# A change to a kernel

A Trainium2 kernel in raw Bass. Each change is traced through the code before it is run; then its result is given, and at the end why.

## The inputs

From the reference program:

~~~python
D_MODEL = 1024
BATCH = 1
SEQ = 512
DEPTH = 1
DEC_BATCH = 8
DEC_SEQ = 1
PAST_LEN = 4096
PAGE_SIZE = 128
CHUNK = 128
A_HEADS = 8
A_HEAD_DIM = D_MODEL // A_HEADS
A_WIDTH = A_HEADS * A_HEAD_DIM
B_HEAD_DIM = 64
B_HEADS = D_MODEL // B_HEAD_DIM
B_WIDTH = B_HEADS * B_HEAD_DIM
W_LORA = 64
A_LORA = 64
G_LORA = 128
SHIFT_WIDTH = 3 * B_WIDTH + W_LORA + A_LORA + G_LORA
OFF_U = 0
OFF_V = A_WIDTH
OFF_SHIFT = 2 * A_WIDTH
OFF_GATE_A = OFF_SHIFT + SHIFT_WIDTH
OFF_GATE_B = OFF_GATE_A + D_MODEL
IN_COLS = OFF_GATE_B + D_MODEL
N_GROUPS = 4
EXPERTS_PER_GROUP = 8
N_EXPERTS = N_GROUPS * EXPERTS_PER_GROUP
TOP_K = 2
D_EXPERT = 256
RMS_EPS = 1e-6
LN_EPS = 1e-5
GN_EPS = 64e-5
kernel_name = 'hybrid_sgu_rwkv7_hmoe_step'
~~~

The reference program's inputs, by name, type and shape:

~~~text
x_prompt: float32 [1, 512, 1024]
x_sample: float32 [8, 1, 1024]
state_wkv: float32 [1, 8, 16, 64, 64]
state_shift: float32 [1, 8, 3328]
norm_mix_w: float32 [1, 1024]
w_in: float32 [1, 1024, 7424]
sgu_ln_w: float32 [1, 8, 128]
sgu_ln_b: float32 [1, 8, 128]
sgu_w_s: float32 [1, 8, 128, 128]
sgu_b: float32 [1, 8, 128]
rwkv_mu: float32 [1, 3328]
w_lora_up: float32 [1, 64, 1024]
w_bias: float32 [1, 1024]
a_lora_up: float32 [1, 64, 1024]
a_bias: float32 [1, 1024]
g_lora_up: float32 [1, 128, 1024]
k_k: float32 [1, 1024]
k_a: float32 [1, 1024]
r_k: float32 [1, 16, 64]
lnx_w: float32 [1, 16, 64]
lnx_b: float32 [1, 16, 64]
proj_a: float32 [1, 1024, 1024]
proj_b: float32 [1, 1024, 1024]
w_out: float32 [1, 1024, 1024]
norm_ffn_w: float32 [1, 1024]
router_group: float32 [1, 1024, 4]
router_group_bias: float32 [1, 4]
router_expert: float32 [1, 1024, 32]
router_expert_bias: float32 [1, 32]
moe_w_gate: float32 [1, 32, 1024, 256]
moe_w_up: float32 [1, 32, 1024, 256]
moe_w_down: float32 [1, 32, 256, 1024]
norm_final_w: float32 [1024]
~~~

## The kernel

This version passes the check below. Parts that the changes do not touch are left out, as marked.

~~~python
import math
from contextlib import ExitStack
import concourse.bass as bass
from concourse import mybir
F32 = mybir.dt.float32
I32 = mybir.dt.int32
ALU = mybir.AluOpType
ACT = mybir.ActivationFunctionType
AX = mybir.AxisListType
P = 128
D = 1024
NK = D // P
TP = 512
TS = 8
T = TP + TS
TH = T // 2
NT = TP // P
HD = 64
NP = D // P
CH = 64
NC = TP // CH
G = 2
GP = NP // G
# ... lines 24 to 31 left out
NG = 4
# ... lines 33 to 43 left out
class Steps:
    def __init__(self, eng, sem, base=0):
        self.eng, self.sem, self.n, self.base = eng, sem, 0, base
    def did(self, ins):
        ins.then_inc(self.sem, 1)
        self.n += 1
    def wait(self):
        self.eng.wait_ge(self.sem, self.base + self.n)
# ... lines 52 to 61 left out
        step.did(eng.scalar_tensor_tensor(out=t, in0=t, scalar=-0.5, in1=x, op0=ALU.mult, op1=ALU.mult))
        step.wait()
        step.did(eng.scalar_tensor_tensor(out=y, in0=t, scalar=1.5, in1=y, op0=ALU.add, op1=ALU.mult))
# ... lines 65 to 67 left out
def split(ap):
    return ap.rearrange("p (a t) -> p a t", a=2)
def vec(m, name):
    start, rows = VEC[name]
    return m.vecs[:, start:start + rows]
def open_phase(nc):
    ctx, sems = ExitStack(), []
    def sem(name):
        sems.append(nc.alloc_semaphore(name))
        return sems[-1]
    def close():
        nc.clear_and_free_semaphores(sems)
        nc.all_engine_barrier()
# ... lines 81 to 94 stand in the diff
    step.did(eng.memset(m.causal[:, :], 1.0))
    select(m.ident[:, :], ALU.not_equal, 0, [[-1, P]], 1, 1.0)
    step.wait()
    eng.sem_inc(s_ident, 1)
    step.wait()
    step.did(eng.memset(m.headones[0:HD, 0:HD], 1.0))
    step.did(eng.memset(m.headones[HD:P, HD:P], 1.0))
    select(m.below[:, :], ALU.is_gt, 0, [[1, P]], -1, 0.0)
    for half in range(2):
        rows = m.causal[HD * half:HD * (half + 1), :]
        select(rows[:, 0:CH], ALU.is_gt, 0, [[1, CH]], -1, 0.0)
        select(rows[:, CH:P], ALU.is_ge, 0, [[1, CH]], -1, 0.0)
    for n, b in enumerate((1,) + LEVELS):
        odd = wide[:, n, :].rearrange("p (a two b) -> p a two b", two=2, b=b)[:, :, 1, :]
        step.wait()
        step.did(eng.memset(odd, 1.0))
# ... lines 111 to 124 stand in the diff
    ctx, sb, ps, sem = open_phase(nc)
    with ctx:
        x = sb("x_tok", [P, NT + 1, D])
        sq = sb("x_sq", [P, D])
        rows = sb("vec_rows", [P, P])
        shift_rows = sb("shift_rows", [TS, SHIFT])
        ms = sb("x_ms", [P, NT + 1])
# ... lines 132 to 138 stand in the diff
        s_x = [sem(f"t_x{j}") for j in range(NT + 1)]
        s_vec, s_shift, s_sq, s_ms, s_rstd, s_scaled, s_xt, s_xe, s_zero = \
            (sem("t_" + n) for n in ("vec", "shift", "sq", "ms", "rstd", "scaled", "xt", "xe", "zero"))
        s_vt, s_ve, s_st, s_se = (sem("t_" + n) for n in ("vt", "ve", "st", "se"))
        s_ident, s_const = sem("t_ident"), sem("t_const")
# ... lines 144 to 150 stand in the diff
                eng.dma_start(x[:, j, :], a["x_prompt"][0, j * P:(j + 1) * P, :]).then_inc(s_x[j], 16)
            eng.dma_start(x[0:TS, NT, :], a["x_sample"][:, 0, :]).then_inc(s_x[NT], 16)
        @block.scalar
        def _(eng):
            for name, (start, n) in VEC.items():
                ap = m.flat[name]
                eng.dma_start(rows[start:start + n, :], ap.rearrange("(r c) -> r c", c=P)).then_inc(s_vec, 16)
            eng.dma_start(shift_rows[:, :], a["state_shift"][0]).then_inc(s_shift, 16)
            eng.wait_ge(s_zero, 1)
            for j in range(NT + 1):
                n = P if j < NT else TS
                eng.wait_ge(s_x[j], 16)
# ... lines 163 to 166 left out
        def _(eng):
# ... lines 168 to 170 left out
            eng.wait_ge(s_st, 1)
# ... lines 172 to 175 left out
            rsqrt(eng, Steps(eng, s_rstd), rstd[:, :], ms[:, :], half[:, :])
# ... lines 177 to 180 left out
            for j in range(NT + 1):
                n = P if j < NT else TS
                for h in range(2):
                    eng.wait_ge(s_xt, 2 * j + h + 1)
                    w = vec(m, "norm_mix_w")[:, 4 * h:4 * h + 4].unsqueeze(2).to_broadcast([P, 4, n])
# ... lines 186 to 188 left out
        def _(eng):
            eng.wait_ge(s_ident, 1)
            eng.wait_ge(s_vec, 16 * len(VEC))
            eng.transpose(psv[:, 0:NVEC], rows[0:NVEC, :], m.ident[0:NVEC, 0:NVEC]).then_inc(s_vt, 1)
            eng.wait_ge(s_shift, 16)
            for c in range(NSH):
                last = eng.transpose(pss[:, c * TS:(c + 1) * TS], shift_rows[:, c * P:(c + 1) * P], m.ident[0:TS, 0:TS])
            last.then_inc(s_st, 1)
            for j in range(NT + 1):
                n = P if j < NT else TS
                eng.wait_ge(s_scaled, j + 1)
                for h in range(2):
                    if j >= 2:
                        eng.wait_ge(s_xe, 2 * (j - 2) + h + 1)
                    for k in range(4):
                        kk = 4 * h + k
                        last = eng.transpose(psx[:, 2 * (j % 2) + h, k * n:(k + 1) * n], x[0:n, j, kk * P:(kk + 1) * P],
                                             m.ident[0:n, 0:n])
# ... lines 207 to 211 left out
    step.did(eng.scalar_tensor_tensor(out=out, in0=diff[:, :], scalar=mu, in1=cols[:, 1:T + 1],
                                      op0=ALU.mult, op1=ALU.add))
# ... lines 214 to 222 left out
def phase_lora_inputs(nc, m, a):
    ctx, sb, ps, sem = open_phase(nc)
    with ctx:
# ... lines 226 to 234 left out
        s_w = [sem("l_w0"), sem("l_w1")]
# ... lines 236 to 238 left out
        def _(eng):
            for n in range(2):
                at = OFF_SHIFT + 3 * D + n * P
                eng.dma_start(w[:, n], w_cols(a["w_in"], slice(at, at + P))).then_inc(s_w[n], 16)
# ... lines 243 to 249 left out
        def _(eng):
            for n in range(2):
                eng.wait_ge(s_w[n], 16)
                project(eng, psp[:, n], w[:, n], m.xT).then_inc(s_p, 1)
            eng.wait_ge(s_wm, 1)
            for h in range(NP):
                last = eng.transpose(psw[:, h // 4, (h % 4) * P:(h % 4 + 1) * P], ws[:, h, :], m.ident[:, :])
# ... lines 257 to 260 left out
        def _(eng):
            for n in range(2):
                eng.wait_ge(s_p, n + 1)
                eng.activation(split(cols[:, n, 1:T + 1]), halves(psp[:, n]), ACT.Copy).then_inc(s_e, 1)
            eng.wait_ge(s_xs, 1)
            eng.activation(m.lora_in[0:HD, :], xs[0:HD, 0, :], ACT.Tanh)
            eng.activation(m.lora_in[HD:P, :], xs[HD:P, 0, :], ACT.Copy)
# ... lines 268 to 270 left out
        def _(eng):
            step = Steps(eng, s_step)
# ... lines 273 to 290 left out
def phase_rkv(nc, m, a):
    ctx, sb, ps, sem = open_phase(nc)
    with ctx:
# ... lines 294 to 304 left out
        carry = sb("rk_carry", [P, NC, CH + 1])
# ... lines 306 to 308 left out
        s_w = [sem("r_w0"), sem("r_w1")]
# ... lines 310 to 317 left out
        def _(eng):
            def load(slot, pair):
                for j in range(3):
                    eng.dma_start(w[:, slot, j], w_cols(a["w_in"], bass.ds(pair * P + (OFF_SHIFT + j * D), P)))\
                       .then_inc(s_w[slot], 16)
                eng.dma_start(lw[0:HD, slot, :], a["w_lora_up"][0, :, bass.ds(pair * P, P)]).then_inc(s_w[slot], 16)
                eng.dma_start(lw[HD:P, slot, :], a["a_lora_up"][0, :, bass.ds(pair * P, P)]).then_inc(s_w[slot], 16)
# ... lines 325 to 331 left out
        def _(eng):
            with eng.Fori(0, NP // 2) as i:
                for h in range(2):
# ... lines 335 to 344 left out
                    eng.wait_ge(s_w[h], i * 80 + 80)
# ... lines 346 to 363 left out
        def _(eng):
            eng.sem_inc(s_cols, 2)
            with eng.Fori(0, NP // 2) as i:
                for h in range(2):
                    def copy_cols(j):
                        eng.wait_ge(s_proj, i * 6 + (3 * h + j + 1))
                        eng.wait_ge(used[j], i * 2 + h + 1)
                        eng.activation(split(cols[j][:, 1:T + 1]), halves(psp[(3 * h + j) % 2]), ACT.Copy).then_inc(s_cols, 1)
# ... lines 372 to 389 left out
        def _(eng):
            step = Steps(eng, s_step)
            for c in cols:
                step.did(eng.memset(c[:, 0:1], 0.0))
            step.did(eng.memset(m.cum[:, :, :].rearrange("p n (c t) -> p n c t", t=CH + 1)[:, :, :, 0:1], 0.0))
# ... lines 395 to 401 left out
            with eng.Fori(0, NP // 2) as i:
                body = Steps(eng, s_step, i * RKV_STEPS + first)
                for h in range(2):
# ... lines 405 to 417 left out
                    body.did(eng.tensor_scalar(at(m.cum).rearrange("p (c t) -> p c t", t=CH + 1)[:, :, 1:CH + 1],
                                               tw[:, 0:TP].rearrange("p (c t) -> p c t", t=CH),
# ... lines 420 to 453 left out
def phase_chunks(nc, m, a):
    ctx, sb, ps, sem = open_phase(nc)
    with ctx:
        pi = sb("ck_pi", [P, NP, CH])
        L = sb("ck_L", [P, NP, 2, P])
        bk = sb("ck_bk", [P, NP, P])
        bkt = sb("ck_bkt", [P, NP, P])
        wv = sb("ck_wv", [P, NP, 2, HD])
        mbs = [sb(f"ck_mb{n}", [P, NP, P]) for n in range(2)]
        nb = sb("ck_nb", [P, NP, CH])
        a1 = sb("ck_a1", [P, NP, CH])
        X = sb("ck_X", [P, NP, CH])
        Z = sb("ck_Z", [P, NP, CH])
        W = sb("ck_W", [P, NP, CH])
        rh = sb("ck_rh", [P, NP, HD])
        st = sb("ck_st", [P, NP, HD])
        sh = m.lora_in[0:3 * NSH, 0:3 * P].rearrange("r (n c) -> r n c", n=3)
        sto = bkt[0:HD]
        bank = [[ps(f"ck_b{g}{n}", [P, 512]) for n in range(4)] for g in range(G)]
        s_step, s_zero, s_px, s_pi, s_ar, s_bk, s_fin, s_sto, s_out = \
            (sem("k_" + n) for n in ("step", "zero", "px", "pi", "ar", "bk", "fin", "sto", "out"))
# ... lines 475 to 487 stand in the diff
        def b4(ap):
            return ap[:, 0:GP * P].rearrange("p (n c) -> p n c", c=P)
        def b64(ap, at=0):
            return ap[:, at:at + GP * HD].rearrange("p (n c) -> p n c", c=HD)
        lo, hi = slice(0, HD), slice(HD, P)
        def own_blocks(eng, out, weights, moving, g):
            for n in range(GP):
                p = g * GP + n
# ... lines 496 to 501 stand in the diff
            return m.cum[:, :, c * (CH + 1) + first:c * (CH + 1) + last]
        def a_r_rows(eng, c, rows, which):
            at = tokens(c)
            eng.tensor_tensor(L[rows, :, which, 0:CH], m.kk[rows, :, at], running(c, 0, CH)[rows], ALU.mult).then_inc(s_ar, 1)
            eng.tensor_tensor(L[rows, :, which, CH:P], m.r[rows, :, at], running(c, 1, CH + 1)[rows], ALU.mult)\
               .then_inc(s_ar, 1)
        def b_k_rows(eng, c, rows):
            at = tokens(c)
            others = hi if rows == lo else lo
            eng.tensor_tensor(bk[rows, :, rows], m.br[rows, :, at], pi[rows, :, :], ALU.mult).then_inc(s_bk, 1)
            eng.tensor_tensor(bk[rows, :, others], m.k[rows, :, at], pi[rows, :, :], ALU.mult).then_inc(s_bk, 1)
        @block.tensor
        def _(eng):
            def scores(c, g):
                b = bank[g]
                eng.wait_ge(s_ar, c * 4 + 4)
                eng.wait_ge(s_bk, c * 4 + 4)
                if c:
                    eng.wait_ge(s_rh_e[g], 2 * c)
                    eng.wait_ge(s_w_e[g], c * NL)
                for n in range(GP):
                    p = g * GP + n
                    for rows, which in ((lo, 0), (hi, 1)):
                        eng.matmul(b4(b[0])[rows, n, :], bk[rows, p, rows], L[rows, p, which, :], start=True, stop=True)
                    for rows, others, which in ((lo, hi, 0), (hi, lo, 1)):
                        last = eng.matmul(b4(b[1])[others, n, :], bk[rows, p, others], L[rows, p, which, :],
                                          start=True, stop=True)
                last.then_inc(s_eo[g], 1)
            def turn_n(c, g):
                eng.wait_ge(s_nb[g], c + 1)
                eng.wait_ge(s_mb[g], c + 1)
                for n in range(GP):
                    for rows in (lo, hi):
                        last = eng.matmul(b64(bank[g][0])[rows, n, :], nb[rows, g * GP + n, :], m.ident[rows, rows],
                                          start=True, stop=True)
                last.then_inc(s_nt[g], 1)
            def turn_bk_v(c, g):
                b = bank[g]
                if c:
                    eng.wait_ge(s_st[g], c)
                    eng.wait_ge(s_y_e[g], c)
                elif g == 1:
                    eng.wait_ge(s_sh_e, 1)
                    eng.wait_ge(s_sv_e, 1)
# ... lines 546 to 556 stand in the diff
                    if lv == 0:
                        eng.wait_ge(s_a1[g], c + 1)
# ... lines 559 to 576 stand in the diff
                for n in range(GP):
                    p = g * GP + n
                    eng.matmul(b64(b[0])[lo, n, :], L[:, p, 0, 0:CH], wv[:, p, 0, :], start=True, stop=True)
                    eng.matmul(b64(b[0])[hi, n, :], L[:, p, 1, 0:CH], wv[:, p, 1, :], start=True, stop=True)
                for n in range(GP):
                    p = g * GP + n
                    eng.matmul(b64(b[0], GP * HD)[lo, n, :], wv[:, p, 0, :], L[:, p, 0, CH:P], start=True, stop=True)
                    last = eng.matmul(b64(b[0], GP * HD)[hi, n, :], wv[:, p, 1, :], L[:, p, 1, CH:P], start=True, stop=True)
# ... lines 585 to 591 stand in the diff
                eng.wait_ge(s_u_e[g], c * 2 + 2)
                for n in range(GP):
                    p = g * GP + n
                    eng.matmul(b64(b[2])[lo, n, :], bkt[:, p, 0:HD], wv[:, p, 0, :], start=True, stop=True)
                    last = eng.matmul(b64(b[2])[hi, n, :], bkt[:, p, HD:P], wv[:, p, 1, :], start=True, stop=True)
                last.then_inc(s_s[g], 1)
                mb = mbs[c % 2]
                for n in range(GP):
                    p = g * GP + n
                    eng.matmul(b64(b[3])[lo, n, :], wv[lo, p, 0, :], mb[lo, p, CH:P], start=True, stop=True)
                    last = eng.matmul(b64(b[3])[hi, n, :], wv[hi, p, 1, :], mb[hi, p, CH:P], start=True, stop=True)
                last.then_inc(s_y[g], 1)
            for n in range(3):
                last = eng.transpose(bank[1][2][0:3 * NSH, n * P:(n + 1) * P],
                                     m.shift_last[:, 3 * n:3 * n + 3, :].rearrange("p t c -> p (t c)"), m.ident[:, :])
# ... lines 607 to 610 left out
            for n in range(6):
                for rows in (lo, hi):
                    last = eng.matmul(bank[1][3][rows, n * HD:(n + 1) * HD],
                                      W[rows, n, :], m.ident[rows, rows], start=True, stop=True)
            last.then_inc(s_sv, 1)
            for c in range(NC):
                for g in range(G):
                    turn_n(c, g)
                for g in range(G):
# ... lines 620 to 622 left out
                for g in range(G):
                    old_state(c, g)
                for lv in range(2, NL):
                    level(c, lv)
                if c + 1 < NC:
                    scores(c + 1, 0)
                for g in range(G):
# ... lines 630 to 632 left out
                for g in range(G):
                    new_state(c, g)
            for g in range(G):
                eng.wait_ge(s_st[g], NC)
                for n in range(GP):
                    last = eng.transpose(b4(bank[g][2])[0:HD, n, :], st[:, g * GP + n, :], m.ident[:, :])
                last.then_inc(s_fin, 1)
        @block.scalar
        def _(eng):
            def exponentials(c):
                eng.wait_ge(s_bk, c * 4)
                eng.activation(pi[:, :, :], running(c, 1, CH + 1), ACT.Exp, scale=-1.0).then_inc(s_pi, 1)
                eng.wait_ge(s_pi, c + 1)
                eng.activation(running(c, 0, CH + 1), running(c, 0, CH + 1), ACT.Exp).then_inc(s_px, 1)
            exponentials(0)
            eng.activation(W[:, 1, :].rearrange("p (b n) -> p b n", b=TS), m.lw_sample[:, :, :].rearrange("p n b -> p b n"),
                           ACT.Exp).then_inc(s_lw, 1)
            for n, t in ((0, m.r), (2, m.k), (3, m.v), (4, m.kk), (5, m.br)):
                eng.activation(W[:, n, :].rearrange("p (b n) -> p b n", b=TS), t[:, :, TP:T].rearrange("p n b -> p b n"),
                               ACT.Copy).then_inc(s_lw, 1)
            eng.wait_ge(s_sh, 1)
            eng.activation(sh[:, :, :], bank[1][2][0:3 * NSH, 0:3 * P].rearrange("r (n c) -> r n c", n=3), ACT.Copy)\
               .then_inc(s_sh_e, 1)
            eng.wait_ge(s_sv, 1)
            eng.activation(m.sv[:, :, :], bank[1][3][:, 0:6 * HD].rearrange("p (n j) -> p n j", n=6), ACT.Copy)\
               .then_inc(s_sv_e, 1)
            for c in range(NC):
                for g in range(G):
                    eng.wait_ge(s_nt[g], c + 1)
                    eng.activation(a1[:, grp(g), :], b64(bank[g][0]), ACT.Copy).then_inc(s_a1[g], 1)
                for g in range(G):
                    if c:
                        eng.wait_ge(s_st[g], c)
                        eng.wait_ge(s_y[g], c)
                        eng.activation(wv[lo, grp(g), 0, :], st[lo, grp(g), :], ACT.Copy).then_inc(s_s0[g], 1)
                for g in range(G):
                    b = bank[g]
                    eng.wait_ge(s_tb[g], c + 1)
                    eng.activation(bkt[:, grp(g), :], b4(b[2]), ACT.Copy).then_inc(s_tb_e[g], 1)
                    eng.activation(wv[hi, grp(g), 0, :], b64(b[3])[hi], ACT.Copy).then_inc(s_tb_e[g], 1)
# ... lines 673 to 683 stand in the diff
                        for g in range(G):
                            eng.wait_ge(s_rhs[g], c + 1)
                            eng.activation(rh[:, grp(g), :], b64(bank[g][0]), ACT.Copy).then_inc(s_rh_e[g], 1)
                            eng.activation(m.r[:, grp(g), tokens(c)], b64(bank[g][0], GP * HD), ACT.Copy).then_inc(s_rh_e[g], 1)
                for g in range(G):
                    eng.wait_ge(s_u[g], c + 1)
                    eng.activation(wv[lo, grp(g), 0, :], b64(bank[g][2])[lo], ACT.Copy).then_inc(s_u_e[g], 1)
            for g in range(G):
                eng.wait_ge(s_fin, g + 1)
                eng.activation(sto[:, grp(g), :], b4(bank[g][2])[0:HD], ACT.Copy).then_inc(s_sto, 1)
        @block.vector
        def _(eng):
            step = Steps(eng, s_step)
            def masked_n(c, g):
                eng.wait_ge(s_eo[g], c + 1)
                eng.tensor_tensor(mbs[c % 2][:, grp(g), :], b4(bank[g][0]),
                                  m.causal[:, :].unsqueeze(1).to_broadcast([P, GP, P]), ALU.mult).then_inc(s_mb[g], 1)
            def masked_k(c, g, rows, which):
                mask = m.causal[:, :].unsqueeze(1).to_broadcast([P, GP, P])
                eng.wait_ge(s_eo[g], c + 1)
                eng.tensor_tensor(L[rows, grp(g), which, :], b4(bank[g][1])[rows], mask[rows], ALU.mult).then_inc(s_lk[g], 1)
            def corrected(c, g):
                eng.wait_ge(s_u[g], c + 1)
                eng.tensor_copy(wv[hi, grp(g), 1, :], b64(bank[g][2])[hi]).then_inc(s_u_e[g], 1)
            def new_state(c, g):
                eng.wait_ge(s_s[g], c + 1)
                if c:
                    eng.wait_ge(s_s0[g], c * 2 + 2)
                step.did(eng.tensor_tensor(st[:, grp(g), :], b64(bank[g][2]), st[:, grp(g), :], ALU.add))
                step.wait()
                eng.tensor_tensor(st[:, grp(g), :], st[:, grp(g), :],
                                  running(c, CH, CH + 1)[:, grp(g), :].to_broadcast([P, GP, HD]), ALU.mult).then_inc(s_st[g], 1)
                y = m.r[:, grp(g), tokens(c)]
                eng.wait_ge(s_y[g], c + 1)
                eng.wait_ge(s_rh_e[g], c * 2 + 2)
                eng.tensor_tensor(y, b64(bank[g][3]), y, ALU.add).then_inc(s_y_e[g], 1)
            eng.wait_ge(s_pi, 1)
            b_k_rows(eng, 0, lo)
            eng.wait_ge(s_px, 1)
            a_r_rows(eng, 0, lo, 0)
            a_r_rows(eng, 0, hi, 1)
            for g in range(G):
                masked_n(0, g)
            for g in range(G):
                masked_k(0, g, hi, 0)
                masked_k(0, g, lo, 1)
# ... lines 730 to 738 stand in the diff
                    for g in range(G):
                        eng.wait_ge(s_w[g], c * NL + lv + 1)
                        eng.tensor_tensor(W[:, grp(g), :], b64(bank[g][1]),
                                          m.levels[:, lv + 1, :].unsqueeze(1).to_broadcast([P, GP, CH]), ALU.mult)\
                           .then_inc(s_w_e[g], 1)
                    if lv == 2 and c + 1 < NC:
                        eng.wait_ge(s_px, c + 2)
                        eng.wait_ge(s_rhs[0], c + 1)
                        eng.wait_ge(s_rhs[1], c + 1)
                        a_r_rows(eng, c + 1, lo, 0)
                if c + 1 < NC:
                    masked_n(c + 1, 0)
                    masked_k(c + 1, 0, hi, 0)
                for g in range(G):
                    corrected(c, g)
                if c + 1 < NC:
                    masked_k(c + 1, 0, lo, 1)
                    masked_n(c + 1, 1)
                for g in range(G):
                    new_state(c, g)
                if c + 1 < NC:
                    masked_k(c + 1, 1, hi, 0)
                    masked_k(c + 1, 1, lo, 1)
        @block.gpsimd
        def _(eng):
            def with_diagonal(c, g):
                eng.wait_ge(s_mb[g], c + 1)
                eng.tensor_tensor(nb[:, grp(g), :], mbs[c % 2][:, grp(g), 0:CH],
                                  m.ident2[:, :].unsqueeze(1).to_broadcast([P, GP, CH]), ALU.add).then_inc(s_nb[g], 1)
                eng.wait_ge(s_nb[g], c + 1)
                if c:
                    eng.wait_ge(s_u[g], c)
                eng.tensor_tensor(X[:, grp(g), :], nb[:, grp(g), :],
                                  m.levels[:, 0, :].unsqueeze(1).to_broadcast([P, GP, CH]), ALU.mult).then_inc(s_x1[g], 1)
            eng.memset(st[:, :, :], 0.0).then_inc(s_zero, 1)
            eng.memset(wv[:, :, :, :], 0.0).then_inc(s_zero, 1)
            eng.wait_ge(s_zero, 2)
            for g in range(G):
                eng.sem_inc(s_s0[g], 2)
            eng.wait_ge(s_pi, 1)
            b_k_rows(eng, 0, hi)
            for g in range(G):
                with_diagonal(0, g)
            for c in range(NC - 1):
                eng.wait_ge(s_pi, c + 2)
                eng.wait_ge(s_tb[0], c + 1)
                eng.wait_ge(s_tb[1], c + 1)
                for rows in (lo, hi):
                    b_k_rows(eng, c + 1, rows)
                eng.wait_ge(s_px, c + 2)
                eng.wait_ge(s_rhs[0], c + 1)
                eng.wait_ge(s_rhs[1], c + 1)
                a_r_rows(eng, c + 1, hi, 1)
                for g in range(G):
                    with_diagonal(c + 1, g)
                eng.wait_ge(s_x1[1], c + 2)
                for g in range(G):
                    eng.wait_ge(s_st[g], c + 1)
                    eng.wait_ge(s_y[g], c + 1)
                    eng.tensor_copy(wv[hi, grp(g), 1, :], st[hi, grp(g), :]).then_inc(s_s0[g], 1)
        @block.sync
        def _(eng):
# ... lines 801 to 808 left out
            eng.wait_ge(s_sto, G)
# ... lines 810 to 812 left out
def phase_gating(nc, m, a):
    ctx, sb, ps, sem = open_phase(nc)
    with ctx:
# ... lines 816 to 823 left out
        st = sb("uv_st", [P, NT + 1, 6])
# ... lines 825 to 857 left out
        def _(eng):
# ... lines 859 to 862 left out
            def turn_v(h):
                eng.wait_ge(s_gv, h + 2)
                eng.wait_ge(s_ve, h + 1)
                for c in range(NT):
                    eng.transpose(pst[:, c * P:(c + 1) * P], gv[:, c * P:(c + 1) * P], m.ident[:, :])
                eng.transpose(psx[0:TS, 0:P], gv[:, TP:T], m.ident[:, :]).then_inc(s_t, 1)
# ... lines 869 to 871 left out
            def spatial(h):
# ... lines 873 to 876 left out
                eng.transpose(psw[:, 0:TS], vn[0:TS, NT, :], m.ident[0:TS, 0:TS]).then_inc(s_sp, 1)
# ... lines 878 to 899 left out
        def _(eng):
# ... lines 901 to 905 left out
            with eng.Fori(0, NP // 2) as i:
                body = Steps(eng, s_step, i * GATING_STEPS)
                for x in range(2):
# ... lines 909 to 911 left out
                    for c in range(NT + 1):
                        n = P if c < NT else TS
                        src = pst[:, c * P:(c + 1) * P] if c < NT else psx[0:TS, 0:P]
                        body.did(eng.bn_stats(st[0:n, c, :], src))
                    body.wait()
                    eng.memset(pause[:, :], 0.0)
                    for c in range(NT + 1):
                        n = P if c < NT else TS
                        body.did(eng.bn_aggr(mv[0:n, c, :], st[0:n, c, :]))
# ... lines 921 to 934 left out
                    body.did(eng.tensor_tensor(vn[:, 0:NT, :], vn[:, 0:NT, :],
                                               lnw[:, hs].unsqueeze(1).to_broadcast([P, NT, P]), ALU.mult))
# ... lines 937 to 939 left out
                    eng.tensor_tensor(vn[:, 0:NT, :], vn[:, 0:NT, :],
                                      lnb[:, hs].unsqueeze(1).to_broadcast([P, NT, P]), ALU.add).then_inc(s_vn, 1)
# ... lines 942 to 944 left out
                    body.did(eng.tensor_tensor(gate[:, 0:TP].rearrange("p (c t) -> p c t", t=P),
                                               pss[:, :].rearrange("p (c t) -> p c t", t=P),
                                               sbias[:, hs].unsqueeze(1).to_broadcast([P, NT, P]), ALU.add))
# ... lines 948 to 959 left out
def phase_merge(nc, m, a):
    ctx, sb, ps, sem = open_phase(nc)
    with ctx:
# ... lines 963 to 989 left out
        over_i = lambda x: x.unsqueeze(1).to_broadcast(full)
        over_j = lambda x: x.unsqueeze(2).to_broadcast(full)
        y_sample = m.r[:, :, TP:T]
        lo, hi = slice(0, HD), slice(HD, P)
# ... lines 994 to 1018 left out
        def _(eng):
# ... lines 1020 to 1025 left out
            for n in range(2 * NP):
# ... lines 1027 to 1038 left out
                if n == 5:
                    eng.wait_ge(s_ys, 1)
                    for rows in (lo, hi):
                        last = eng.matmul(psn[0][rows, 0:HD], ys[rows, :], m.ident[rows, rows], start=True, stop=True)
# ... lines 1043 to 1062 left out
        def _(eng):
            for n in range(2 * NP):
# ... lines 1065 to 1073 left out
                for p in pairs(n):
                    eng.wait_ge(s_l, p + 1)
                    eng.activation(split(og[:, p, :]), halves(psl), ACT.Copy).then_inc(s_og, 1)
# ... lines 1077 to 1092 left out
        def _(eng):
            step = Steps(eng, s_step)
# ... lines 1095 to 1097 left out
            def state(c):
# ... lines 1099 to 1102 left out
                if c == 1:
                    do(eng.tensor_reduce(sa[:, :], T1, AX.X, ALU.add))
                if c == 2:
                    do(eng.tensor_tensor(T1, m.S[:, :, :], over_i(wr[:, :]), ALU.mult))
                if c == 3:
                    do(eng.tensor_reduce(ys[:, :], T1, AX.X, ALU.add))
                if c == 4:
                    step.did(eng.tensor_tensor(dots[:, 0, :], b, r, ALU.mult))
                    do(eng.tensor_tensor(dots[:, 1, :], k, r, ALU.mult))
                    do(eng.tensor_reduce(dot[:, :], dots[:, :, :], AX.X, ALU.add))
# ... lines 1113 to 1124 left out
            for n in range(2 * NP):
# ... lines 1126 to 1140 left out
                if n == 7:
# ... lines 1142 to 1145 left out
                    do(eng.tensor_tensor(y_sample, y_sample, vec(m, "lnx_w").unsqueeze(2).to_broadcast(row), ALU.mult))
                    do(eng.tensor_tensor(y_sample, y_sample, m.bonus[:, :, TP:T], ALU.add))
                    do(eng.tensor_tensor(y_sample, y_sample, vec(m, "lnx_b").unsqueeze(2).to_broadcast(row), ALU.add))
# ... lines 1149 to 1170 left out
        def _(eng):
            eng.wait_ge(s_ybs, 1)
            step = Steps(eng, s_pool)
# ... lines 1174 to 1190 left out
def phase_tail(nc, m, a):
    ctx, sb, ps, sem = open_phase(nc)
    NTT = NT + 1
    NL = NG + NE
    with ctx:
# ... lines 1196 to 1275 left out
        s_x = [sem(f"o_in{j}") for j in range(NTT)]
        s_tok = [sem(f"o_tok{j}") for j in range(NTT)]
        s_keep = [sem(f"o_keep{j}") for j in range(NTT)]
        (s_w, s_o, s_os, s_lo, s_x2, s_sq, s_ms, s_xn, s_t1, s_t2, s_ts, s_te, s_te2, s_tes, s_r, s_lg, s_rts, s_zero,
         s_step) = (sem("o_" + n) for n in ("w", "o", "os", "lo", "x2", "sq", "ms", "xn", "t1", "t2", "ts", "te", "te2",
                                            "tes", "r", "lg", "rts", "zero", "step"))
        s_io, s_mb, s_rank, s_slot, s_tot, s_listed, s_need, s_over, s_listed_x, s_d, s_e, s_exp, s_passes = \
            (sem("g_" + n) for n in ("io", "mb", "rank", "slot", "tot", "listed", "need", "over", "listed_x", "d", "e",
                                     "exp", "passes"))
        s_in = [sem(f"e_x{n}") for n in range(2)]
        s_y = [sem(f"e_y{n}") for n in range(2)]
# ... lines 1287 to 1306 left out
        def _(eng):
            eng.dma_start(w_parts[1], a["w_out"][0, NK // 2 * P:D].rearrange("(k p) c -> p k c", p=P)).then_inc(s_w, 16)
            for j in range(NT):
                eng.dma_start(x2w[:, j, :], a["x_prompt"][0, j * P:(j + 1) * P, :]).then_inc(s_x[j], 16)
            eng.dma_start(x2s[0:TS, :], a["x_sample"][:, 0, :]).then_inc(s_x[NT], 16)
# ... lines 1312 to 1349 left out
            eng.wait_ge(s_y[0], n * 16 + NE // 2 * 16)
            eng.wait_ge(s_y[1], NE // 2 * 16)
# ... lines 1352 to 1363 left out
        def _(eng):
# ... lines 1365 to 1377 left out
            def scatter(x, rows):
                eng.indirect_dma_start(out=m.d_y2, out_offset=bass.IndirectOffsetOnAxis(ap=rows, axis=0),
                                       in_=yo[:, x, :], in_offset=None, bounds_check=4 * PITCH - 1, oob_is_err=False)\
                   .then_inc(s_y[x], 16)
# ... lines 1382 to 1415 left out
        def _(eng):
# ... lines 1417 to 1478 left out
            eng.wait_ge(s_w, 16)
# ... lines 1480 to 1496 left out
            eng.wait_ge(s_mb, 1)
# ... lines 1498 to 1506 left out
            eng.wait_ge(s_mb, 2)
# ... lines 1508 to 1513 left out
            eng.wait_ge(s_mb, 3)
# ... lines 1515 to 1533 left out
            def turn_h(out):
                eng.transpose(psh[:, 0:P], sg[:, out, :], m.ident[:, :]).then_inc(s_ht, 1)
# ... lines 1536 to 1594 left out
            def kept(ps2, j):
                for h in range(2):
                    eng.matmul(ps2[:, h, :], m.ident[:, :], fx[:, j, h * 512:(h + 1) * 512], start=True, stop=False,
# ... lines 1598 to 1613 left out
        def _(eng):
# ... lines 1615 to 1625 left out
            def evacuate(j, half, s_from, s_to):
# ... lines 1627 to 1629 left out
                eng.activation(xnT[:, j % 2, 4 * half:4 * half + 4, :], psT[:, half, :].rearrange("p (k t) -> p k t", t=P),
                               ACT.Copy).then_inc(s_to, 1)
# ... lines 1632 to 1654 left out
            def rows(at):
                eng.activation(xgT[:, at, 0:4, :], psT[:, 0, :].rearrange("p (k s) -> p k s", s=P), ACT.Copy).then_inc(s_xgT, 1)
            def silu(out, scale):
                eng.activation(sg[:, out, :], psg[out][:, 0:P], ACT.Silu, scale=scale).then_inc(s_sg, 1)
            def hidden(out):
                eng.activation(hT[:, out, :, :], psh[:, 0:P].rearrange("p (k s) -> p k s", s=CAP), ACT.Copy).then_inc(s_hte, 1)
# ... lines 1661 to 1701 left out
        def _(eng):
            step = Steps(eng, s_step)
# ... lines 1704 to 1708 left out
            def add(j):
                eng.wait_ge(s_x[j], 16)
# ... lines 1711 to 1733 left out
            def choose(group):
# ... lines 1735 to 1737 left out
                for j in group:
                    n = size[j]
                    eng.scalar_tensor_tensor(out=logits[0:n, at[j], :], in0=psr[0:n, j * NL:(j + 1) * NL],
# ... lines 1741 to 1744 left out
                w32, b4, b32, most = trial[:, 0:count, :], q4[:, 0:count, :], marks[:, 0:count, :], mx[:, 0:count]
                def pick(src, best, order_of, scratch, width, out, op):
                    full = [P, count, width]
                    do(eng.tensor_reduce(best, src, AX.X, ALU.max))
# ... lines 1749 to 1751 left out
                    else:
                        do(eng.tensor_tensor(scratch, src, best.unsqueeze(2).to_broadcast(full), ALU.is_ge))
                        do(eng.tensor_tensor(scratch, scratch, order_of.unsqueeze(1).to_broadcast(full), ALU.mult))
                    do(eng.tensor_reduce(most, scratch, AX.X, ALU.max))
                    do(eng.tensor_tensor(out, scratch, most.unsqueeze(2).to_broadcast(full), op))
                pick(lg[:, :, 0:NG], pg[:, here], pr[:, NE - NG:NE], b4, NG, b4, ALU.is_lt)
                by_group = lambda ap: ap.rearrange("p t (g e) -> p t g e", g=NG)
                for n in range(count):
                    step.did(eng.scalar_tensor_tensor(
                        out=w32[:, n, :].rearrange("p (g e) -> p g e", g=NG), in0=b4[:, n, :].unsqueeze(2).to_broadcast([P, NG, EG]),
                        scalar=-3e38, in1=lg[:, n, NG:NL].rearrange("p (g e) -> p g e", g=NG), op0=ALU.mult, op1=ALU.add))
# ... lines 1763 to 1766 left out
                eng.tensor_tensor(member[:, here, :], oh[:, 0, here, :], oh[:, 1, here, :], ALU.add).then_inc(s_mb, 1)
                for c in range(2):
                    step.did(eng.tensor_tensor(at_list[:, here, c, 0:NE], oh[:, c, here, :],
                                               val[:, c, here].unsqueeze(2).to_broadcast([P, count, NE]), ALU.mult))
                for i in range(first, first + count):
                    step.did(eng.tensor_scalar(at_list[:, i, :, NE:2 * NE], oh[:, :, i, :], rstd[:, i:i + 1], None, ALU.mult))
            def place(first, last):
# ... lines 1774 to 1778 left out
                do(eng.tensor_reduce(rk[:, :, there].rearrange("p c t -> p t c"), mine[:, 0:count, :, :], AX.X, ALU.add))
                full = [P, 2, CAP]
                for i in range(first, last):
                    last_one = eng.tensor_tensor(at_slot[:, i, :, :], slots.unsqueeze(1).to_broadcast(full),
                                                 rk[:, :, i].unsqueeze(2).to_broadcast(full), ALU.is_equal)
# ... lines 1784 to 1788 left out
            eng.tensor_tensor(m.rt[:, :, :], m.rt[:, :, :], vec(m, "norm_ffn_w").unsqueeze(2).to_broadcast([P, NK, NL]),
# ... lines 1790 to 1824 left out
            eng.tensor_tensor(gx[:, :, :], logits[:, :, 0:NG], pg[:, :].unsqueeze(2).to_broadcast([P, NTT, NG]), ALU.subtract)\
# ... lines 1826 to 1841 left out
            def result_block(k):
                eng.wait_ge(s_down, k + 1)
                if k >= 2:
                    eng.wait_ge(s_y[k % 2], 16 * (k // 2))
# ... lines 1846 to 1848 left out
            def weights():
                eng.wait_ge(s_exp, 2)
                do(eng.tensor_reduce(pg[:, :], gx[:, :, :], AX.X, ALU.add))
# ... lines 1852 to 1854 left out
            def extras():
# ... lines 1856 to 1861 left out
                do(eng.tensor_tensor(past, end[:, :].unsqueeze(1).to_broadcast([P, EXTRA, NE]),
                                     nth[:, :].unsqueeze(2).to_broadcast([P, EXTRA, NE]), ALU.is_le))
                do(eng.tensor_reduce(owner[:, :], past, AX.X, ALU.add))
# ... lines 1865 to 1867 left out
            def overflow_lists():
# ... lines 1869 to 1872 left out
                do(eng.tensor_tensor(work, oh[:, :, :, :], late[:, :].unsqueeze(1).unsqueeze(1).to_broadcast([P, 2, NTT, NE]), ALU.mult))
                do(eng.tensor_reduce(lates[:, :, :], work, AX.X, ALU.add))
# ... lines 1875 to 1880 left out
                do(eng.tensor_tensor(flags, nth[:, :].unsqueeze(1).unsqueeze(1).to_broadcast(lists16),
                                     lates[:, :, :].unsqueeze(3).to_broadcast(lists16), ALU.is_equal))
                do(eng.tensor_tensor(at_list_x[:, :, :, 0:EXTRA], flags, val[:, :, :].unsqueeze(3).to_broadcast(lists16), ALU.mult))
                for c in range(2):
                    do(eng.tensor_tensor(flags[:, c], flags[:, c], rstd[:, :].unsqueeze(2).to_broadcast([P, NTT, EXTRA]), ALU.mult))
                slots64 = [P, 2, NTT, CAP]
                do(eng.tensor_tensor(at_slot_x, slots.unsqueeze(1).unsqueeze(1).to_broadcast(slots64),
                                     spot[:, :, :].unsqueeze(3).to_broadcast(slots64), ALU.is_equal))
# ... lines 1889 to 1917 left out
            for d, j in enumerate((0, 2)):
                for c in range(2):
                    step.did(eng.tensor_scalar(diag[:, d, c, :], m.ident[:, :], m.weight[:, c, at[j]:at[j] + 1], None, ALU.mult))
# ... lines 1921 to 1923 left out
            with eng.Fori(0, n) as q:
# ... lines 1925 to 1930 left out
                eng.wait_ge(s_y[0], q * 16 + NE // 2 * 16)
# ... lines 1932 to 1978 left out
def build(nc, a):
# ... lines 1980 to 1988 left out
    whole, sb = scope()
    with whole:
# ... lines 1991 to 1993 left out
        m.s_rt = whole.enter_context(nc.semaphore("s_rt"))
        m.s_w_out = whole.enter_context(nc.semaphore("s_w_out"))
        m.s_gate_up = [whole.enter_context(nc.semaphore(f"s_gate_up{x}")) for x in range(SLOTS)]
        m.s_down = [whole.enter_context(nc.semaphore(f"s_down{x}")) for x in range(SLOTS)]
        m.ident, m.below, m.ones = (sb(n, [P, P]) for n in ("ident", "below", "ones"))
        m.vecs = sb("vecs", [P, NVEC])
        m.weight = sb("weight", [P, 2, NT + 1])
        m.passes = sb("passes", [P, 2], I32)
        m.block_expert = sb("block_expert", [P, EXTRA], I32)
        wide = m.wide = [sb(n, [P, NK * T]) for n in ("xT", "bonus_all", "r_all")]
        m.xT, m.bonus, m.r = (t.rearrange("p (k t) -> p k t", t=T) for t in wide)
        m.wgu = [t[:, 0:NK * 2 * DE].rearrange("p (n k f) -> p n k f", n=2, f=DE) for t in wide]
# ... lines 2006 to 2012 stand in the diff
            m.half_bias = sb("half_bias", [P, 2, NP])
            m.lw_sample = sb("lw_sample", [P, NP, TS])
            m.lora_in = sb("lora_in", [P, T])
            m.gate_in = sb("gate_in", [P, T])
            m.sv = sb("sv", [P, 6, HD])
            m.wst = sb("wst", [P, NP, P])
            m.w00 = sb("w00", [P, NP])
            rwkv, sb = scope()
            with rwkv:
                m.k, m.kk, m.br, m.v = (sb(n + "_all", [P, NP, T]) for n in ("k", "kk", "br", "v"))
                m.cum = sb("cum_all", [P, NP, NC * (CH + 1)])
                phase_tokens(nc, m, a)
                phase_lora_inputs(nc, m, a)
# ... lines 2026 to 2030 left out
            m.S = mixer.enter_context(nc.sbuf_tensor("S", [P, HD, HD], F32))
# ... lines 2032 to 2043 left out
        late, sb = scope()
# ... lines 2045 to 2065 left out
~~~

## The check

Each version is built for the chip and then run in the instruction-level simulator with its race detector on. The run must end, and the outputs must be finite and agree with the reference within bounds. A version can fail by a data race, a semaphore race, a deadlock, NaN or inf, wrong values, a read of memory that it has not written, or a refusal by the build. The simulator fills memory that was never written with NaN and refuses most reads of bytes that still belong to an earlier tile.

## Change 1, to the kernel above

~~~diff
--- before.py
+++ after.py
@@ -81,14 +81,13 @@
     ctx.callback(close)
     return ctx, (lambda n, s, d=F32: ctx.enter_context(nc.sbuf_tensor(n, s, d))), \
         (lambda n, s, d=F32: ctx.enter_context(nc.psum_tensor(n, s, d))), sem
-def constants(eng, m, step, s_ident, wide, wide1t):
+def constants(eng, m, step, s_ident, wide):
     def select(view, op, base, pattern, cm, fill):
         step.wait()
         step.did(eng.affine_select(out=view, in_=view, compare_op=op, fill=fill, base=base,
                                    pattern=pattern, channel_multiplier=cm))
     step.did(eng.memset(m.ident[:, :], 0.0))
     step.did(eng.memset(wide[:, :, :], 0.0))
-    step.did(eng.memset(wide1t[:, :], 0.0))
     step.did(eng.memset(m.headones[:, :], 0.0))
     step.did(eng.memset(m.below[:, :], 1.0))
     step.did(eng.memset(m.ones[:, :], 1.0))
@@ -111,14 +110,10 @@
         select(odd, ALU.is_ge, 0, [[-2 * b, P // (2 * b)], [0, b]], 1, 0.0)
         select(odd, ALU.is_ge, b - 1, [[2 * b, P // (2 * b)], [0, b]], -1, 0.0)
         select(wide[:, n, :], ALU.not_equal, 0, [[-1, P]], 1, 1.0)
-    even = wide1t[:, :].rearrange("p (a two) -> p a two", two=2)[:, :, 0]
-    select(even, ALU.not_equal, -1, [[-2, P // 2]], 1, 1.0)
-    select(wide1t[:, :], ALU.not_equal, 0, [[-1, P]], 1, 1.0)
     step.wait()
     for half in range(2):
         own = slice(HD * half, HD * (half + 1))
         step.did(eng.tensor_copy(m.levels[own, :, :], wide[own, :, own]))
-        step.did(eng.tensor_copy(m.level1t[own, :], wide1t[own, own]))
         step.did(eng.tensor_copy(m.ident2[own, :], m.ident[own, own]))
     step.wait()
 def phase_tokens(nc, m, a):
@@ -132,7 +127,6 @@
         rstd = sb("x_rstd", [P, NT + 1])
         half = sb("x_half", [P, NT + 1])
         wide = sb("wide_levels", [P, 1 + len(LEVELS), P])
-        wide1t = sb("wide_level1t", [P, P])
         psx = ps("ps_x", [P, 4, 512])
         psv = ps("ps_v", [P, 512])
         pss = ps("ps_s", [P, 512])
@@ -144,7 +138,7 @@
         block = ctx.enter_context(nc.Block())
         @block.gpsimd
         def _(eng):
-            constants(eng, m, Steps(eng, s_const), s_ident, wide, wide1t)
+            constants(eng, m, Steps(eng, s_const), s_ident, wide)
         @block.sync
         def _(eng):
             for j in range(NT):
@@ -475,13 +469,12 @@
         s_lw, s_sv, s_sh, s_sv_e, s_sh_e = (sem("k_" + n) for n in ("lw", "sv", "sh", "sv_e", "sh_e"))
         def pair_sems(name):
             return [sem(f"k_{name}{g}") for g in range(G)]
-        s_eo, s_tb, s_nt, s_w, s_xz, s_rhs, s_u, s_y, s_s = \
-            (pair_sems(n) for n in ("eo", "tb", "nt", "w", "xz", "rhs", "u", "y", "s"))
-        s_mb, s_lk, s_nb, s_tb_e, s_a1, s_x1, s_z1, s_w_e, s_xz_e, s_rh_e, s_u_e, s_y_e, s_st, s_s0 = \
-            (pair_sems(n) for n in ("mb", "lk", "nb", "tb_e", "a1", "x1", "z1", "w_e", "xz_e", "rh_e", "u_e", "y_e",
+        s_eo, s_tb, s_nt, s_w, s_x, s_z, s_rhs, s_u, s_y, s_s = \
+            (pair_sems(n) for n in ("eo", "tb", "nt", "w", "x", "z", "rhs", "u", "y", "s"))
+        s_mb, s_lk, s_nb, s_tb_e, s_a1, s_x1, s_z1, s_w_e, s_x_e, s_z_e, s_rh_e, s_u_e, s_y_e, s_st, s_s0 = \
+            (pair_sems(n) for n in ("mb", "lk", "nb", "tb_e", "a1", "x1", "z1", "w_e", "x_e", "z_e", "rh_e", "u_e", "y_e",
                                     "st", "s0"))
         NL = len(LEVELS)
-        NX = 2 * NL - 1
         block = ctx.enter_context(nc.Block())
         def grp(g):
             return slice(g * GP, (g + 1) * GP)
@@ -496,6 +489,10 @@
                 for rows in (lo, hi):
                     last = eng.matmul(out[rows, n, :], weights[rows, p, :], moving[rows, p, :], start=True, stop=True)
             return last
+        def heads(g):
+            for n in range(GP):
+                for own, other in ((lo, hi), (hi, lo)):
+                    yield n, g * GP + n, own, other
         def tokens(c):
             return slice(c * CH, (c + 1) * CH)
         def running(c, first, last):
@@ -546,11 +543,12 @@
                 for n in range(GP):
                     p = g * GP + n
                     eng.transpose(b4(b[2])[:, n, :], bk[:, p, :], m.ident[:, :])
-                for n in range(GP):
-                    p = g * GP + n
-                    for rows, others in ((lo, hi), (hi, lo)):
-                        last = eng.matmul(b64(b[3])[others, n, :], m.v[rows, p, tokens(c)], m.ident[rows, rows],
-                                          start=True, stop=True)
+                for n, p, own, other in heads(g):
+                    eng.matmul(b64(b[3])[other, n, :], m.v[own, p, tokens(c)], m.ident[own, own], start=True, stop=True)
+                eng.wait_ge(s_x1[g], c + 1)
+                for n, p, own, other in heads(g):
+                    last = eng.matmul(b64(b[3], GP * CH)[other, n, :], X[own, p, :], m.ident[own, own],
+                                      start=True, stop=True)
                 last.then_inc(s_tb[g], 1)
             def level(c, lv):
                 for g in range(G):
@@ -559,18 +557,25 @@
                         eng.wait_ge(s_x1[g], c + 1)
                         eng.wait_ge(s_lk[g], 2 * c + 2)
                     else:
-                        eng.wait_ge(s_xz_e[g], c * NX + 2 * lv - 1)
-                    own_blocks(eng, b64(bank[g][1]), a1, X, g).then_inc(s_w[g], 1)
+                        eng.wait_ge(s_x_e[g], c * NL + lv)
+                    for n, p, own, other in heads(g):
+                        last = eng.matmul(b64(bank[g][1])[other, n, :], a1[own, p, :], X[own, p, :], start=True, stop=True)
+                    last.then_inc(s_w[g], 1)
                 for g in range(G):
                     if lv == 0:
                         eng.wait_ge(s_z1[g], c + 1)
                         eng.wait_ge(s_tb_e[g], c * 3 + 3)
                     else:
-                        eng.wait_ge(s_xz_e[g], c * NX + 2 * lv)
+                        eng.wait_ge(s_z_e[g], c * (NL - 1) + lv)
                     eng.wait_ge(s_w_e[g], c * NL + lv + 1)
-                    own_blocks(eng, b64(bank[g][2]), Z, W, g).then_inc(s_xz[g], 1)
+                    for n, p, own, other in heads(g):
+                        new_x = eng.matmul(b64(bank[g][2])[own, n, :], Z[other, p, :], W[other, p, :], start=True, stop=True)
+                        if lv < NL - 1:
+                            new_z = eng.matmul(b64(bank[g][3])[other, n, :], W[other, p, :], Z[other, p, :],
+                                               start=True, stop=True)
+                    new_x.then_inc(s_x[g], 1)
                     if lv < NL - 1:
-                        own_blocks(eng, b64(bank[g][3]), W, Z, g).then_inc(s_xz[g], 1)
+                        new_z.then_inc(s_z[g], 1)
             def old_state(c, g):
                 b = bank[g]
                 eng.wait_ge(s_s0[g], c * 2 + 2)
@@ -585,7 +590,7 @@
                 last.then_inc(s_rhs[g], 1)
             def corrected(c, g):
                 eng.wait_ge(s_rh_e[g], c * 2 + 2)
-                eng.wait_ge(s_xz_e[g], c * NX + NX)
+                eng.wait_ge(s_x_e[g], c * NL + NL)
                 own_blocks(eng, b64(bank[g][2]), X, rh, g).then_inc(s_u[g], 1)
             def new_state(c, g):
                 b = bank[g]
@@ -673,11 +678,12 @@
                     eng.activation(wv[lo, grp(g), 1, :], b64(b[3])[lo], ACT.Copy).then_inc(s_tb_e[g], 1)
                 for lv in range(NL):
                     for g in range(G):
-                        eng.wait_ge(s_xz[g], c * NX + 2 * lv + 1)
-                        eng.activation(X[:, grp(g), :], b64(bank[g][2]), ACT.Copy).then_inc(s_xz_e[g], 1)
-                        if lv < NL - 1:
-                            eng.wait_ge(s_xz[g], c * NX + 2 * lv + 2)
-                            eng.activation(Z[:, grp(g), :], b64(bank[g][3]), ACT.Copy).then_inc(s_xz_e[g], 1)
+                        eng.wait_ge(s_x[g], c * NL + lv + 1)
+                        eng.activation(X[:, grp(g), :], b64(bank[g][2]), ACT.Copy).then_inc(s_x_e[g], 1)
+                    if lv < NL - 1:
+                        for g in range(G):
+                            eng.wait_ge(s_z[g], c * (NL - 1) + lv + 1)
+                            eng.activation(Z[:, grp(g), :], b64(bank[g][3]), ACT.Copy).then_inc(s_z_e[g], 1)
                     if lv == 0 and c + 1 < NC:
                         exponentials(c + 1)
                     if lv == 1:
@@ -730,9 +736,8 @@
             eng.wait_ge(s_zero, 2)
             for c in range(NC):
                 for g in range(G):
-                    eng.wait_ge(s_a1[g], c + 1)
-                    eng.tensor_tensor(Z[:, grp(g), :], a1[:, grp(g), :],
-                                      m.level1t[:, :].unsqueeze(1).to_broadcast([P, GP, CH]), ALU.mult).then_inc(s_z1[g], 1)
+                    eng.wait_ge(s_tb[g], c + 1)
+                    eng.tensor_copy(Z[:, grp(g), :], b64(bank[g][3], GP * CH)).then_inc(s_z1[g], 1)
                 for lv in range(NL):
                     if lv == 0 and c == 0:
                         eng.wait_ge(s_sv, 1)
@@ -2006,7 +2011,7 @@
         mixer, sb = scope()
         with mixer:
             m.headones, m.causal = (sb(n, [P, P]) for n in ("headones", "causal"))
-            m.ident2, m.level1t = (sb(n, [P, CH]) for n in ("ident2", "level1t"))
+            m.ident2 = sb("ident2", [P, CH])
             m.levels = sb("levels", [P, 1 + len(LEVELS), CH])
             m.shift_prev = sb("shift_prev", [P, NSH, TS])
             m.shift_last = sb("shift_last", [P, TS + 1, NSH])
~~~

### Trace

1. The diff, in order.
 - `constants` loses `wide1t` and the copies into `m.level1t`; `phase_tokens` loses the `wide1t` buffer and argument.
 - `phase_chunks` splits `s_xz`/`s_xz_e` into `s_x`, `s_z`, `s_x_e`, `s_z_e` (two semaphores each) and drops `NX`. It adds the generator `heads`.
 - `turn_bk_v` waits on `s_x1` and writes transposes of X into `bank[g][3]`, columns 256 to 511.
 - `level` writes W to the opposite half of bank 1 and takes Z and W from that half. The X and Z matmuls are interleaved.
 - `corrected` waits on `s_x_e`.
 - Scalar evacuates X for both groups, then Z for both.
 - Vector fills Z from bank 3 instead of `a1 * level1t`.
 - `m.level1t` is no longer allocated.

2. Removed mask. The printed uses of `level1t`, `wide1t` and `NX` all go together. The memset, two selects and the copies leave; the `step.wait()` after the level loop stays, so `wide` and `ident` are complete before they are copied. `Steps` counts whatever was issued, so its waits follow.

3. Shapes. GP = 8/2 = 4, CH = 64, so `b64(b[3], GP * CH)` is columns 256:512 of a 512-column fp32 bank. V occupies 0:256. Both fit in one 2 KiB bank and are disjoint. Operands at partitions 0 or 64 with output in the other half already occur in `scores`, and row and column tile starts at 0 and 64 are legal for these 64-partition blocks. Four more semaphores leave the phase below the 256 on the core, of which some are reserved: it has 9 + 5 single ones and 50 paired ones.

4. Are the values the same? `nb` is transposed into `a1` in its own half. For own=lo, X[lo] gives X^T at Z[hi]. W is `a1[lo].T @ X[lo]` = nb X, placed at W[hi]. New X[lo] is `Z[hi].T @ W[hi]` = X W. New Z[hi] is `W[hi].T @ Z[hi]` = (X W)^T. The hi head mirrors this. The mask on W is `m.levels`, made from the diagonal blocks of `wide`; its select patterns repeat every 2b, so both halves carry the same mask when 2b divides 64. The values of LEVELS are left out; a 64-wide recursion needs b up to 32. X returns to its own half, where `corrected` reads it. The algebra holds.

5. Does `turn_bk_v` read X too early or deadlock? `with_diagonal(c,g)` increments `s_x1[g]` to c+1 after writing X. At c=0 it needs `s_mb` and `s_nb` only. At c=3 it needs `s_u[g] >= 3`, from the earlier `corrected(2,g)`. It stands after waits for `s_tb >= 3` and `s_rhs >= 3`, also from chunk 2. `turn_n(3,g)`, earlier on PE, already needs its `s_nb` increment, so group 1's scores are done too. At c=7 the same holds with 7. No link of the new wait leads back to this chunk's `s_tb`.

6. Bank 3 reuse. For c > 0 `s_y_e[g] >= c` covers Vector's read of y. At c=0, g=1, `s_sv_e` covers the 384 columns of sample data in `bank[1][3]`. The transposes therefore write a bank whose readers are done. `start=True` clears bits and not data, so the V columns remain readable.

7. Z written by Vector. It waits `s_tb[g] >= c+1`, placed on the last X transpose; matmuls complete in order, so V, bk and X^T have all landed. The same wait is past PE's last Z read of chunk c-1. The dropped `s_a1` wait protected only the read of `a1`; PE keeps its own `s_a1` wait. PE's level 0 waits `s_z1` and `s_tb_e >= 3c+3` before overwriting banks 2 and 3, covering both readers.

8. Counts, with NL unprinted; 5 is used by hand. `s_x` and `s_x_e` gain 5 per chunk, `s_z` and `s_z_e` gain 4. At c=0, lv=1, PE waits x_e 1 and z_e 1, Scalar's first increments. At c=3, lv=2, it waits 17 and 14: 15+2 and 12+2. At c=7, lv=4, it waits 39 and 32, with `corrected` at 40. Scalar waits s_x at 36 to 40 and s_z at 29 to 32 in the last chunk. All match for any NL.

9. Interleaved matmuls. The last new X comes before the last new Z. Could Scalar overwrite something in use after `s_x`? It writes X, which these matmuls do not read, and reads bank 2 while the last Z matmul writes bank 3. Z is overwritten only after `s_z`, on the final matmul, which is also past all new-X reads of Z. Vector writes W at lv+1 after `s_w`, issued on PE after the whole previous level, so W is free.

10. Scalar order. X g0, X g1, Z g0, Z g1. PE's level lv issues g0 and g1 fully without a wait on this level's evacuations, so no cycle. At the last level no Z is made and none is awaited. `exponentials(c+1)` waits `s_bk`, which needs `s_tb` of chunk c and nothing later.

11. Two readers of bank 3. After `s_tb[g]`, Scalar reads `b4(b[2])` and then `b64(b[3])[hi]` and `[lo]`; Vector reads `b64(bank[g][3], GP * CH)` over all 128 partitions. Nothing orders these two. The columns differ, but the bank and quadrants are shared, and the Trainium skill's PSUM page says that reads against reads in one bank and quadrant collide on the chip. Whether it counts depends on the check: the stated race is two unordered accesses to the same memory, and no bytes are shared and neither side writes. By start order, Scalar begins with the wide bank 2 copy of 512 elements per partition (about 600 ns), while Vector's 256-element copy of bank 3 takes about 400 ns by the skill's cost table, so for g=0 they would tend to miss each other. Vector's g=1 copy reads another group's bank while Scalar is still on group 0. This stays an open risk, not closed by a wait.

12. Forecast. Waits, counts and algebra close, with no unwritten read. The riskiest new access is Vector's copy of bank 3; its data is closed by `eng.wait_ge(s_tb[g], c + 1)` and its overwrite by `s_z1`. The remaining doubt is the unordered same-bank read with Scalar, which would be met as a bank conflict. A pass is the likelier result.

Verdict before the run: it passes the check (chance of passing: 69 in 100).

### Result

The version failed with a data race.

~~~text
PsumBankConflict: PSUM bank conflict (core 0): Activation READ(ck_b03) and the earlier DVE READ(ck_b03) both use PSUM bank 3, partitions 64-95, and nothing orders them: the earlier instruction is DVE instruction #262 and engine Activation is only synchronized with DVE instructions through #257.
Prior Instruction I-5447 : DVE TensorCopy wait:S[k_tb0]>=1 out=[dt.float32@ck_Z_set:[[512, 128], [1, 256]]] in=[dt.float32@ck_b03_set+256:[[512, 128], [1, 256]]]  update:S[k_z10]++1
Current Instruction I-4891 : ACT Activation out=[dt.float32@ck_wv_set+65536:[[1024, 64], [128, 4], [1, 64]]] in=[dt.float32@ck_b03_set+32768:[[512, 64], [1, 256]], 0, 1, 0] func=ActivationFunctionType.Copy  update:S[k_tb_e0]++1
~~~

## Trying a fix

Step 11 found this. DVE #262 is Vector's `tensor_copy` from `b64(bank[g][3], GP * CH)`; I-4891 is Scalar's `wv[hi, ...]` copy from `ck_b03`, partitions 64-95, ordered only through #257. Scalar must wait for `s_z1[g]` before its two bank 3 copies; the bank 2 copy may precede it.

~~~diff
--- before.py
+++ after.py
@@ -675,4 +675,5 @@
                     eng.wait_ge(s_tb[g], c + 1)
                     eng.activation(bkt[:, grp(g), :], b4(b[2]), ACT.Copy).then_inc(s_tb_e[g], 1)
+                    eng.wait_ge(s_z1[g], c + 1)
                     eng.activation(wv[hi, grp(g), 0, :], b64(b[3])[hi], ACT.Copy).then_inc(s_tb_e[g], 1)
                     eng.activation(wv[lo, grp(g), 1, :], b64(b[3])[lo], ACT.Copy).then_inc(s_tb_e[g], 1)
~~~

`s_z1[g]` gains one per chunk when Vector's read ends, so `c + 1` orders both Scalar reads of bank 3 after it, for both groups. Vector's copy needs only `s_tb[g]` of this chunk and earlier Vector work, not `s_tb_e`, so no cycle appears. PE still waits for both readers before overwriting the bank. The remaining risk is another conflict that this first one hid, since the left-out lines cannot be recounted. Chance of passing: 88 in 100.

The patched version passed the check.

The run confirms the order and the absence of a deadlock in the simulator; the patched version was not run on a chip. The patch cures the fault and keeps the whole change, giving up the overlap of Vector's Z copy with Scalar's two `wv` copies. "Scalar must wait" is too strong: the opposite order, Vector waiting on `s_tb_e[g]` for `3 * c + 3` before its copy, would separate the reads too.

## Why change 1 failed

The rule is the one in the Trainium skill's PSUM page: two engines may not access one bank and quadrant together, reads against reads included. `s_tb` orders each reader after PE only. Before the change Vector made Z from `a1` and `level1t`, so Scalar alone read this bank here. A chip would be harmed whenever the reads overlap: the page measured error 1004 and wrong data for overlapping readers. This kernel on a chip: not run.

The trace in hindsight. Step 11 found the exact pair and wrote "Nothing orders these two", then discounted it: "the stated race is two unordered accesses to the same memory, and no bytes are shared and neither side writes". The printed check names only "a data race" and does not limit it to shared bytes or to writes, and the skill page cited in that same step includes reads against reads at disjoint columns. Both were available before the run.

The timing estimate, about 600 ns against 400 ns, could not close it either. An estimate of start times is not a wait, and the message asks only whether anything orders the two.

Step 12 then named Vector's copy the riskiest access but closed it with `s_tb` and `s_z1`, which in the failing version order it against PE alone. In the patched version Scalar waits on `s_z1` as well. The ranking in step 12 put a conflict that no wait in the code ruled out below "A pass is the likelier result".

Step 10 has a harmless slip: `exponentials(c+1)` waits for `s_bk` at 4(c+1), which is chunk c's own `b_k_rows`. Those need `s_tb` of chunk c-1 (none for chunk 0), not of chunk c, so the finding of no cycle stands.

The counts in steps 3 and 8 stand on a recount: 14 single and 50 paired semaphores, and the level waits match for any NL.

To carry over. When a change moves a second engine's read into a PSUM bank that another engine evacuates after the same semaphore, look for a wait between the two readers by bank and 32-partition quadrant. Disjoint columns, read-only access and estimated timing do not close it.
